# A change to a kernel

A Trainium2 kernel in Tile for eight cores. Each change is traced through the code before it is run; then its result is given, and at the end why.

## The inputs

From the reference program:

~~~python
D_MODEL = 1024
BATCH = 1
SEQ = 1024
DEPTH = 1
ATT_HEADS = 16
ATT_KV_HEADS = 4
ATT_GROUP = ATT_HEADS // ATT_KV_HEADS
ATT_HEAD_DIM = 64
WINDOW = 128
DN_HEADS = 8
DN_HEAD_DIM = 128
CONV_K = 4
CHUNK = 64
D_FF = 4 * D_MODEL
ATT_Q_W = ATT_HEADS * ATT_HEAD_DIM
ATT_KV_W = ATT_KV_HEADS * ATT_HEAD_DIM
DN_W = DN_HEADS * DN_HEAD_DIM
IN_SPLITS = (ATT_Q_W, ATT_KV_W, ATT_KV_W, DN_W, DN_W, DN_W, DN_W, DN_HEADS, DN_HEADS, D_MODEL, D_MODEL)
D_IN = ATT_Q_W + 2 * ATT_KV_W + 4 * DN_W + 2 * DN_HEADS + 2 * D_MODEL
ALPHA = (2 * DEPTH) ** 0.25
BETA_INIT = (8 * DEPTH) ** -0.25
LN_EPS = 1e-5
RMS_EPS = 1e-6
ADA_SCALE = 0.2
kernel_name = "hybrid_swa_sink_gdn_parallel_deepnorm_adaln"
_drawn_inputs = setup_float32
def setup_float32(seed: int = 0) -> dict:
    key = jax.random.key(0)
    ks = jax.random.split(key, 24)
    nrm = jax.random.normal
    L, D = DEPTH, D_MODEL
    dt = jnp.exp(jax.random.uniform(ks[8], (L, DN_HEADS), minval=np.log(1e-3), maxval=np.log(1e-1)))
    return {
        "x": nrm(ks[0], (BATCH, SEQ, D), jnp.float32),
        "c": nrm(ks[1], (BATCH, D), jnp.float32),
        "w_ada": nrm(ks[2], (L, D, 6 * D), jnp.float32) * (ADA_SCALE * D ** -0.5),
        "b_ada": nrm(ks[3], (L, 6 * D), jnp.float32) * 0.01,
        "w_in": nrm(ks[4], (L, D, D_IN), jnp.float32) * D ** -0.5,
        "conv_w": nrm(ks[5], (L, CONV_K, 3 * DN_W), jnp.float32) * CONV_K ** -0.5,
        "a_log": jnp.log(jax.random.uniform(ks[6], (L, DN_HEADS), minval=1.0, maxval=16.0)),
        "dt_bias": dt + jnp.log(-jnp.expm1(-dt)),
        "sinks": nrm(ks[7], (L, ATT_HEADS), jnp.float32),
        "dn_norm_w": 1.0 + 0.02 * nrm(ks[9], (L, DN_HEAD_DIM), jnp.float32),
        "w_oa": nrm(ks[10], (L, ATT_Q_W, D), jnp.float32) * ATT_Q_W ** -0.5,
        "w_ob": nrm(ks[11], (L, DN_W, D), jnp.float32) * DN_W ** -0.5,
        "w_out": nrm(ks[12], (L, D, D), jnp.float32) * (BETA_INIT * D ** -0.5),
        "ln1_g": 1.0 + 0.02 * nrm(ks[13], (L, D), jnp.float32),
        "ln1_b": 0.02 * nrm(ks[14], (L, D), jnp.float32),
        "w_ff1": nrm(ks[15], (L, D, D_FF), jnp.float32) * D ** -0.5,
        "b_ff1": 0.02 * nrm(ks[16], (L, D_FF), jnp.float32),
        "w_ff2": nrm(ks[17], (L, D_FF, D), jnp.float32) * (BETA_INIT * D_FF ** -0.5),
        "b_ff2": 0.02 * nrm(ks[18], (L, D), jnp.float32),
        "ln2_g": 1.0 + 0.02 * nrm(ks[19], (L, D), jnp.float32),
        "ln2_b": 0.02 * nrm(ks[20], (L, D), jnp.float32),
    }
def setup_float32(seed=0):
    import zlib
    import numpy as np
    out = dict(_drawn_inputs(seed))
    spreads = {}
    factors = {'b_ada': 4.918,
     'sinks': 200.0,
     'dn_norm_w': 24.949,
     'ln1_b': 2.77,
     'b_ff1': 4.669,
     'b_ff2': 4.067,
     'ln2_g': 22.849,
     'ln2_b': 23.695,
     'w_oa': 4.531,
     'ln1_g': 2.677}
    for name, (base, spread) in spreads.items():
        noise = np.random.default_rng([zlib.crc32(name.encode()), seed]).standard_normal(out[name].shape)
        drawn = base * np.exp(spread * noise) if base else spread * noise
        out[name] = __import__('jax').numpy.asarray(drawn.astype(out[name].dtype))
    for name, factor in factors.items():
        out[name] = (out[name] * factor).astype(out[name].dtype)
    return out
def setup_inputs():
    return {k: jnp.asarray(v).astype(jnp.bfloat16) for k, v in setup_float32(0).items()}
~~~

## The kernel

This version passes the check below. Parts that the changes do not touch are left out, as marked.

~~~python
import numpy as np
import ml_dtypes
from concourse import mybir
from concourse.replica_groups import get_cc_xor_peer_info
import concourse.bass as bass
import concourse.tile as tile
BF = mybir.dt.bfloat16
F32 = mybir.dt.float32
AF = mybir.ActivationFunctionType
ALU = mybir.AluOpType
AX = mybir.AxisListType
G = [list(range(8))]
ALPHA = 2.0 ** 0.25
P = 128
def input_shard_spec():
    a = ("core_a", "core_b", "hbm")
    return {
        "w_ada": (None, a, None),
        "c": (None, a),
        "sinks": (None, a),
        "a_log": (None, a),
        "dt_bias": (None, a),
    }
def _constants():
    i = np.arange(P)[:, None]
    j = np.arange(P)[None, :]
# ... lines 27 to 42 left out
def kernel(tc, ins, outs):
    nc = tc.nc
    pid = nc.partition_id()
    kv = pid // 2
    x, w_in, w_ada = ins["x"][0], ins["w_in"][0], ins["w_ada"][0]
    cst_dram = nc.inline_tensor(_constants(), name="cmats")
    def bc(ap, n):
        return ap.unsqueeze(2).to_broadcast([ap.shape[0], ap.shape[1], n])
    def bcm(ap, n):
        return ap.unsqueeze(1).to_broadcast([ap.shape[0], n, ap.shape[1]])
    def after(a, b, sync=True):
        cls = mybir.DependencyClass.Sync if sync else mybir.DependencyClass.NoSync
        tc.add_manual_dep(a.ins, b.ins.name, mybir.DependencyInfo(cls, mybir.DependencyReason.DATA), reason="order")
    cpool = tc.tile_pool(name="const", bufs=1)
    bpool = tc.tile_pool(name="big", bufs=1)
    ppool = tc.tile_pool(name="psum", bufs=1, space=bass.MemoryType.PSUM)
    with cpool as cp, bpool as bp, ppool as ps:
        def mm():
            return dict(tag="mm", bufs=2)
        def tr():
            return dict(tag="tr", bufs=2)
        def at():
            return dict(tag="at", bufs=2)
        K = 1024
        def big(shape, name, off, dt=BF):
            return bp.tile(list(shape), dt, name=name, offset=int(off * K))
        uT = big([P, 8, 1024], "uT", 0)
        wT = big([P, 8, 512], "wT", 16)
        wA = big([P, 8, P], "wA", 24)
        wB = big([P, 8, 144], "wB", 30)
        xr = [big([P, 2, 1024], f"xr{b}", 33 + 4 * b) for b in range(4)]
        wada = big([P, 6144], "wada", 49)
        dgw = big([P, 12, P], "dgw", 61)
        wg = [big([P, 8, 512], f"wg{i}", off) for i, off in enumerate((80, 88, 49, 112))]
        woa = big([P, 8, 1024], "woa", 64)
        wob = big([P, 8, 1024], "wob", 80)
        cb = cp.tile([P, 1], BF, name="cb")
        pack = cp.tile([P, P], BF, name="pack")
        pack2 = cp.tile([P, P], BF, name="pack2")
        nc.vector.memset(pack[:], 0.0)
        nc.vector.memset(pack2[:], 0.0)
        with tc.manual_schedule(engines={mybir.EngineType.SP}):
# ... lines 85 to 88 left out
            nc.scalar.dma_start(out=pack[0:12, :], in_=cwv[:, bass.ds(pid * P, P)])
            def load_x(j):
                return nc.sync.dma_start(out=xr[j][:], in_=x[j * 256:(j + 1) * 256, :].rearrange("(b p) d -> p b d", p=P))
            load_x(0)
            load_x(1)
            winv = w_in.rearrange("(k p) c -> p k c", p=P)
            T_OFF = {"k": 2560, "q": 1536, "v": 3584, "a": 0}
            T_IDX = {"k": 0, "q": 1, "v": 2, "a": 3}
            def load_T(t):
                i = T_IDX[t]
                return nc.sync.dma_start(out=wT[:, :, i * P:(i + 1) * P], in_=winv[:, :, bass.ds(pid * P + T_OFF[t], P)])
            ident = cp.tile([P, P], BF, name="ident")
            ones = cp.tile([P, P], BF, name="ones")
# ... lines 102 to 105 left out
            mhalf = cp.tile([P, 16], F32, name="mhalf")
            nc.gpsimd.memset(mhalf[:], -0.5)
            cm = cp.tile([P, 1280], BF, name="cm")
            MASK = {l: cm[:, (l - 1) * 64:l * 64] for l in range(2, 6)}
# ... lines 110 to 112 left out
            cth = cp.tile([P, 1], F32, name="cth")
            cact = cp.tile([P, 1], BF, name="cact")
# ... lines 115 to 117 left out
            mod = cp.tile([P, 48], F32, name="mod")
            def mod_partial(t0, t1, nm):
                n = t1 - t0
                pm = ps.tile([P, n], F32, name="pm" + nm, **tr())
                for t in range(t0, t1):
                    nc.tensor.matmul(pm[:, t - t0:t - t0 + 1], lhsT=wada[:, t * P:(t + 1) * P], rhs=cact[:], start=True, stop=True)
                part = cp.tile([P, n], F32, name="modp" + nm)
                return part, nc.vector.tensor_copy(part[:], pm[:])
            def mod_reduce(t0, t1, nm, part):
                gat = cp.tile([P, 8, t1 - t0], F32, name="modg" + nm)
                with tc.collective(replica_groups=G, shared_outs=[gat[:]], sems=1) as cc:
                    inc = cc.remote_dma_broadcast_einops(gat[:], part[:], remote_sem=cc.sems[0], repeat="R p f -> S p R f")
                    cc.wait_inc(cc.sems[0], inc, acquire=[gat[:]])
                return nc.vector.tensor_reduce(mod[:, t0:t1], gat[:].rearrange("p r f -> p f r"), axis=AX.X, op=ALU.add)
            part, part_done = mod_partial(0, 16, "a")
# ... lines 133 to 140 left out
            sml = cp.tile([P, 4], BF, name="sml")
# ... lines 142 to 149 left out
            nc.sync.dma_start(out=pack2[8:16, :], in_=ins["ln1_b"][0].rearrange("(a b) -> a b", b=P))
            nc.sync.dma_start(out=pack2[16:48, :], in_=ins["b_ff1"][0].rearrange("(a b) -> a b", b=P))
            nc.sync.dma_start(out=pack2[48:49, :], in_=ins["dn_norm_w"][:, :])
            nc.sync.dma_start(out=wada[:, 2048:6144], in_=w_ada[:, 2048:6144])
            for i in (0, 1, 3):
                last_load = nc.sync.dma_start(out=wg[i][:], in_=winv[:, :, 5648 + 512 * i:6160 + 512 * i])
        XT = (dict(tag="c0"), dict(tag="c1"), at(), at())
        def x_transposes(hf):
            tiles = []
            for kp in range(4):
                xt = ps.tile([P, 2, 512], BF, name=f"xt{hf}{kp}", **(XT[kp] if hf == 0 or kp > 1 else tr()))
                for b in range(4):
                    for kk in range(2):
                        k = 2 * kp + kk
                        nc.tensor.transpose(xt[:, kk, b * P:(b + 1) * P], xr[2 * hf + b // 2][:, b % 2, k * P:(k + 1) * P], ident[:])
                tiles.append(xt)
            return tiles
        packT = cp.tile([P, 60], F32, name="packT")
        pk = ps.tile([P, P], BF, name="pk", **tr())
# ... lines 169 to 171 left out
        mod1 = cp.tile([P, 8], F32, name="mod1")
        nc.vector.tensor_scalar(mod1[:], in0=packT[:, 20:28], scalar1=1.0, scalar2=None, op0=ALU.add)
        nc.vector.tensor_tensor(mod[:, 0:8], in0=mod[:, 0:8], in1=packT[:, 12:20], op=ALU.add)
        mod_done = nc.vector.tensor_tensor(mod[:, 8:16], in0=mod[:, 8:16], in1=mod1[:], op=ALU.add)
        def u_evac(hf, tiles):
            for k in range(8):
                src = tiles[k // 2][:, k % 2, :]
                dst = uT[:, k, hf * 512:(hf + 1) * 512]
                if k not in (1, 4, 6):
                    last = nc.vector.tensor_scalar(dst, in0=src, scalar1=mod[:, 8 + k:9 + k], scalar2=mod[:, k:k + 1], op0=ALU.mult, op1=ALU.add)
                else:
                    nc.scalar.activation(dst, src, AF.Identity, bias=mod[:, k:k + 1], scale=mod[:, 8 + k:9 + k])
            return last
        u_evac(0, xts)
        u_done = u_evac(1, x_transposes(1))
        def CW(t, j):
            return dgw[:, j * 3 + {"q": 0, "k": 1, "v": 2}[t], :]
        nc.gpsimd.tensor_tensor(out=dgw[:], in0=bcm(ident[:], 12), in1=bc(packT[:, 0:12], P), op=ALU.mult)
        gG = cp.tile([P, 2048], BF, name="gG")
        uTo = cp.tile([P, 8, P], BF, name="uTo")
        gt = {"g1": big([P, 1024], "gtg1", 26), "g2": cp.tile([P, 1024], BF, name="gtg2")}
        gt_rows = []
        obT = cp.tile([P, 8, P], BF, name="obT")
        oaT = cp.tile([P, 8, P], BF, name="oaT")
        with tc.tile_pool(name="ph1", bufs=1) as wp:
            EOFF = {"sqk": 45.5, "sqq": 45.5, "qz": 96, "kT2": 100}
            def w2(name, shape=(P, 8, P)):
                if name in EOFF:
                    return big(shape, name, EOFF[name])
                return wp.tile(list(shape), BF, name=name, tag={"glhs": "gl", "dge": "gl", "Kb": "kb", "vb": "kb", "KbT": "kbt", "ATm": "kbt"}.get(name, name))
            Mbd, Moff, Tf = w2("Mbd"), w2("Moff"), w2("Tf")
            TTb = [[w2(f"TTb{q}{i}", (P, 4, P)) for i in range(2)] for q in range(2)]
            qz = w2("qz", (P, 2, 1024))
            for t in (Mbd, Moff, Tf, qz):
                nc.vector.memset(t[:], 0.0)
            def proj_T(t, hf):
                i = T_IDX[t]
                p = ps.tile([P, 512], F32, name=f"pj{t}{hf}", **mm())
                for k in range(8):
                    nc.tensor.matmul(p[:], lhsT=wT[:, k, i * P:(i + 1) * P], rhs=uT[:, k, hf * 512:(hf + 1) * 512], start=(k == 0), stop=(k == 7))
                return p
            def conv_silu(t):
                slot = {"k": 0, "q": 1, "v": 0}[t]
                xc = big([P, 1027], "xc" + t, 41 + 2.03125 * slot)
                th = big([P, 1024], "th" + t, 33 + 4 * slot, F32)
                h = w2("h" + t, (P, 1024))
                nc.gpsimd.memset(xc[:, 0:3], 0.0)
                for hf in range(2):
                    p = proj_T(t, hf)
                    nc.scalar.activation(xc[:, 3 + hf * 512:3 + (hf + 1) * 512], p[:], AF.Copy)
                    y = ps.tile([P, 512], F32, name=f"y{t}{hf}", **(XT[hf] if t == "k" else mm()))
                    for j in range(4):
                        nc.tensor.matmul(y[:], lhsT=CW(t, j), rhs=xc[:, hf * 512 + j:hf * 512 + j + 512], start=(j == 0), stop=(j == 3))
                    s = slice(hf * 512, (hf + 1) * 512)
                    nc.scalar.activation(th[:, s], y[:], AF.Tanh, scale=0.5)
                    nc.vector.scalar_tensor_tensor(h[:, s], in0=th[:, s], scalar=1.0, in1=y[:], op0=ALU.add, op1=ALU.mult)
                return h
            def inv_norm(h, nm, mul):
                sq = w2("sq" + nm, (P, 1024))
                nc.vector.tensor_tensor(sq[:], in0=h[:], in1=h[:], op=ALU.mult)
                pss = ps.tile([P, 8], F32, name="ss" + nm, **tr())
                for n in range(8):
                    nc.tensor.matmul(pss[:, n:n + 1], lhsT=sq[:, n * P:(n + 1) * P], rhs=ones[:, 0:1], start=True, stop=True)
                r = wp.tile([P, 8], F32, name="r" + nm)
                nc.vector.tensor_scalar(r[:], in0=pss[:], scalar1=mul, scalar2=4e-6 * mul, op0=ALU.mult, op1=ALU.add)
                ri = wp.tile([P, 8], F32, name="ri" + nm)
                return ri, nc.gpsimd.tensor_tensor(out=ri[:], in0=r[:], in1=mhalf[:, 0:8], op=ALU.pow), r
# ... lines 239 to 242 left out
            kdI = wp.tile([P, 8, 256], BF, name="kdI")
            addT = wp.tile([P, 8, 256], BF, name="addT")
            H0, H1 = slice(0, 64), slice(64, 128)
            for q in range(2):
                Q = slice(4 * q, 4 * q + 4)
                pkr = ps.tile([P, 4, P], BF, name=f"pkr{q}", **tr())
# ... lines 249 to 252 left out
            for q in range(2):
                Q = slice(4 * q, 4 * q + 4)
                pt = ps.tile([P, 4, P], BF, name=f"pkTh{q}", **tr())
# ... lines 256 to 260 left out
            ba = wp.tile([P, 8, 16], F32, name="ba")
            for b0, nb in ((0, 3), (3, 3), (6, 2)):
                pb = ps.tile([P, 3, 144], F32, name=f"pb{b0}", **mm())
# ... lines 264 to 270 left out
            smf = wp.tile([P, 4], F32, name="smf")
            after(nc.vector.tensor_copy(smf[:], sml[:]), u_done, sync=False)
            nsink = wp.tile([P, 2], F32, name="nsink")
            nc.vector.tensor_scalar(nsink[:], in0=smf[:, 2:4], scalar1=-1.0, scalar2=None, op0=ALU.mult)
            bsel = wp.tile([P, 8, 2], F32, name="bsel")
            nc.vector.tensor_copy(bsel[:, :, 0:1], ba[:, :, bass.ds(pid, 1)])
            nc.vector.tensor_copy(bsel[:, :, 1:2], ba[:, :, bass.ds(pid + 8, 1)])
            beta = wp.tile([P, 8], F32, name="beta")
            nc.scalar.activation(beta[:], bsel[:, :, 0], AF.Tanh, scale=0.5)
            nc.vector.tensor_scalar(beta[:], in0=beta[:], scalar1=1.0, scalar2=0.5, op0=ALU.add, op1=ALU.mult)
            ea = wp.tile([P, 1], F32, name="ea")
            nc.scalar.activation(ea[:], smf[:, 0:1], AF.Exp)
            sz = wp.tile([P, 8], F32, name="sz")
            az = wp.tile([P, 8], F32, name="az")
# ... lines 285 to 289 left out
            gb = wp.tile([P, 8], BF, name="gb")
            nc.vector.tensor_scalar(gb[:], in0=sz[:], scalar1=ea[:, 0:1], scalar2=-1.0, op0=ALU.mult, op1=ALU.mult)
            nb_ = wp.tile([P, 24], F32, name="nb_")
            nc.vector.tensor_scalar(nb_[:, 0:8], in0=beta[:], scalar1=-1.0, scalar2=None, op0=ALU.mult)
            nc.vector.tensor_scalar(nb_[:, 16:24], in0=beta[:], scalar1=0.5, scalar2=None, op0=ALU.mult)
            for q in range(2):
                Q = slice(4 * q, 4 * q + 4)
                nc.vector.tensor_tensor(Kb[:, Q, :], in0=Kh[:, Q, :], in1=bc(nb_[:, 4 * q:4 * q + 4], P), op=ALU.mult)
                pt = ps.tile([P, 4, P], BF, name=f"pkTb{q}", **tr())
# ... lines 299 to 301 left out
            pg = ps.tile([P, 16], F32, name="pg", **tr())
            after(nc.tensor.matmul(pg[:, 0:8], lhsT=triU, rhs=gb[:], start=True, stop=True), kb_last, sync=False)
            nc.tensor.matmul(pg[:, 8:16], lhsT=ones[:], rhs=gb[:], start=True, stop=True)
            gc = wp.tile([P, 24], F32, name="gc")
            nc.vector.tensor_copy(gc[:, 0:16], pg[:])
            nc.vector.tensor_tensor(gc[:, 16:24], in0=gc[:, 8:16], in1=gc[:, 0:8], op=ALU.subtract)
            eg = wp.tile([P, 24], F32, name="eg")
            nc.scalar.activation(eg[:], gc[:], AF.Exp)
            egb = wp.tile([P, 16], BF, name="egb")
# ... lines 311 to 313 left out
            DT = w2("DT")
            for q in range(2):
                pd = ps.tile([P, 4, P], F32, name=f"pd{q}", **tr())
# ... lines 317 to 321 left out
            for q in range(2):
                Q = slice(4 * q, 4 * q + 4)
                pM = ps.tile([P, 4, P], F32, name=f"pM{q}", **tr())
# ... lines 325 to 330 left out
            packT2 = cp.tile([P, 49], F32, name="packT2")
            pk2 = ps.tile([P, P], BF, name="pk2", **tr())
# ... lines 333 to 336 left out
            for nm, t0 in (("g1", 16), ("g2", 40)):
                gtb = wp.tile([P, 8], BF, name="gtb" + nm)
# ... lines 339 to 341 left out
                for q in range(2):
                    def emit(nm=nm, q=q, dg=dg):
                        pgt = ps.tile([P, 512], F32, name=f"pgt{nm}{q}", **tr())
                        nc.tensor.matmul(pgt[:], lhsT=ones[:], rhs=dg[:, 4 * q:4 * q + 4, :].rearrange("p a b -> p (a b)"), start=True, stop=True)
                        nc.scalar.activation(gt[nm][:, q * 512:(q + 1) * 512], pgt[:], AF.Identity, bias=1.0)
                    gt_rows.append(emit)
            ATm = w2("ATm")
            lt, AT, A = [], [], []
            for q in range(2):
                Q = slice(4 * q, 4 * q + 4)
# ... lines 352 to 354 left out
                lp = ps.tile([P, 4, 64], F32, name=f"lp{q}", **tr())
                for i in range(4):
                    nc.tensor.matmul(lp[:, i, :], lhsT=Mbd[:, 4 * q + i, :], rhs=identc, start=True, stop=True)
                t = wp.tile([P, 4, 64], BF, name=f"A{q}", tag=f"Pe{q}", bufs=2)
                nc.vector.tensor_tensor(t[:], in0=lp[:], in1=bcm(mask4, 4), op=ALU.mult)
                A.append(t)
            for q in range(2):
                xp = ps.tile([P, 4, 64], F32, name=f"xp{q}", **tr())
# ... lines 363 to 366 left out
                X1 = wp.tile([P, 4, 64], BF, name=f"X1{q}", tag=f"Pe{q}", bufs=2)
                nc.scalar.activation(X1[:], xp[:], AF.Copy)
                a = ps.tile([P, 4, 64], F32, name=f"lt{q}", tag=f"c{q}")
# ... lines 370 to 373 left out
            for l in range(1, 6):
                for q in range(2):
                    Te = wp.tile([P, 4, 2, 64], BF, name=f"Te{l}{q}", tag=f"Te{q}", bufs=2)
                    nc.scalar.activation(Te[:], lt[q][:].unsqueeze(2).to_broadcast([P, 4, 2, 64]), AF.Copy)
                    W = ps.tile([P, 512], F32, name=f"W{l}{q}", **tr())
# ... lines 379 to 384 left out
                    Pe = wp.tile([P, 4, 64], BF, name=f"Pe{l}{q}", tag=f"Pe{q}", bufs=2)
# ... lines 386 to 394 left out
                    else:
                        Q = slice(4 * q, 4 * q + 4)
                        nc.gpsimd.tensor_copy(Tf[H0, Q, H0], Te[H0, :, 0, :])
                        nc.gpsimd.tensor_copy(Tf[H1, Q, H1], Te[H1, :, 0, :])
                        t6 = ps.tile([P, 4, 64], F32, name=f"t6{q}", **tr())
                        for i in range(4):
                            nc.tensor.matmul(t6[:, i, :], lhsT=TTe[:, i, :], rhs=Pe[:, i, :], start=True, stop=True)
                        nc.scalar.activation(Tf[H1, Q, H0], t6[H1, :, :], AF.Copy)
            for hf in range(2):
                p = proj_T("a", hf)
                for h in range(2):
                    nc.scalar.activation(qz[64 * h:64 * h + 64, h, hf * 512:(hf + 1) * 512], p[64 * h:64 * h + 64, :], AF.Copy, scale=-0.125)
            kT2 = w2("kT2", (P, 1024))
            pkt = ps.tile([P, 8, P], BF, name="pkt", **at())
# ... lines 409 to 412 left out
            mx = wp.tile([P, 16], F32, name="mx")
            den = wp.tile([P, 16], F32, name="den")
            es = wp.tile([P, 16], F32, name="es")
            for n in range(8):
# ... lines 417 to 419 left out
                sc = ps.tile([P, 2, 256], F32, name=f"sc{n}", **at())
# ... lines 421 to 436 left out
                pT = wp.tile([P, 4, P], BF, name="pT", tag="pT", bufs=2)
# ... lines 438 to 444 left out
            poa = ps.tile([P, 8, P], BF, name="poa", **at())
# ... lines 446 to 450 left out
            hq = conv_silu("q")
            _, _, rq2 = inv_norm(hq, "q", 128.0)
            eq = wp.tile([P, 8], F32, name="eq")
            nc.vector.tensor_scalar(eq[:], in0=rq2[:], scalar1=128e-6, scalar2=None, op0=ALU.mult)
            hv = conv_silu("v")
            zs = wp.tile([P, 8, P], BF, name="zs")
            for q in range(2):
                pA = ps.tile([P, 4, P], F32, name=f"pA{q}", **mm())
# ... lines 459 to 462 left out
                thz = big([P, 4, P], f"thz{q}", 57 + 2 * q, F32)
                nc.scalar.activation(thz[:], pA[:], AF.Tanh, scale=0.5)
                nc.vector.scalar_tensor_tensor(zs[:, 4 * q:4 * q + 4, :], in0=thz[:], scalar=1.0, in1=pA[:], op0=ALU.add, op1=ALU.mult)
            nc.gpsimd.tensor_copy(uTo[:], uT[:, :, bass.ds(pid * P, P)])
            def gate(c, tag):
                pgg = ps.tile([P, 512], F32, name=f"pgg{c}", **tag)
                for k in range(8):
                    nc.tensor.matmul(pgg[:], lhsT=uTo[:, k, :], rhs=wg[c][:, k, :], start=(k == 0), stop=(k == 7))
                nc.scalar.activation(gG[:, c * 512:(c + 1) * 512], pgg[:], AF.Tanh, scale=0.5)
            gate(0, dict(tag="c0"))
            gate(1, dict(tag="c1"))
            nc.gpsimd.tensor_tensor(out=kdI[:, :, 0:P], in0=Kh[:], in1=bc(eg[:, 16:24], P), op=ALU.mult)
            nc.gpsimd.tensor_tensor(out=nkbg[:], in0=Kh[:], in1=bc(nb_[:, 8:16], P), op=ALU.mult)
            for q in range(2):
                pI = ps.tile([P, 4, P], F32, name=f"pI{q}", **mm())
                for i in range(4):
                    n = 4 * q + i
                    nc.tensor.matmul(pI[:, i, :], lhsT=KhT[:, n, :], rhs=hq[:, n * P:(n + 1) * P], start=True, stop=True)
                nc.vector.tensor_tensor(kdI[:, 4 * q:4 * q + 4, P:256], in0=pI[:], in1=DT[:, 4 * q:4 * q + 4, :], op=ALU.mult)
            dge = w2("dge")
            for out_, col in ((dge[:], 0), (addT[:, :, 0:P], 8)):
                after(nc.gpsimd.tensor_tensor(out=out_, in0=bcm(ident[:], 8), in1=bc(egb[:, col:col + 8], P), op=ALU.mult), rk_done, sync=False)
            for q in range(2):
                pe = ps.tile([P, 4, P], F32, name=f"pe{q}", **mm())
                nc.tensor.matmul(pe[:], lhsT=ones[:], rhs=dge[:, 4 * q:4 * q + 4, :], start=True, stop=True)
                nc.vector.tensor_tensor(addT[:, 4 * q:4 * q + 4, P:256], in0=pe[:], in1=hq[:, q * 512:(q + 1) * 512].rearrange("p (n c) -> p n c", c=P), op=ALU.mult)
            pvr = ps.tile([P, 8, P], BF, name="pvr", **mm())
            for n in range(8):
                nc.tensor.transpose(pvr[:, n, :], hv[:, n * P:(n + 1) * P], ident[:])
            vb = w2("vb")
            nc.vector.tensor_tensor(vb[:], in0=pvr[:], in1=bc(nb_[:, 16:24], P), op=ALU.mult)
            XY = wp.tile([P, 8, 256], BF, name="XY")
            AQ = wp.tile([P, 8, 256], BF, name="AQ")
            for j in range(4):
                px = ps.tile([P, 2, 256], F32, name=f"px{j}", **tr())
                for i in range(2):
                    n = 2 * j + i
                    nc.tensor.matmul(px[:, i, :], lhsT=Tf[:, n, :], rhs=kdI[:, n, :], start=True, stop=True)
                nc.scalar.activation(XY[:, 2 * j:2 * j + 2, :], px[:], AF.Copy)
                pa = ps.tile([P, 2, 256], F32, name=f"pa{j}", **at())
                for i in range(2):
                    n = 2 * j + i
                    nc.tensor.matmul(pa[:, i, :], lhsT=nkbg[:, n, :], rhs=XY[:, n, :], start=True, stop=True)
                nc.vector.tensor_tensor(AQ[:, 2 * j:2 * j + 2, :], in0=pa[:], in1=addT[:, 2 * j:2 * j + 2, :], op=ALU.add)
            obr = wp.tile([P, 8, P], BF, name="obr")
            po = []
            for q in range(2):
                t = ps.tile([P, 4, P], F32, name=f"po{q}", tag=f"c{q}")
# ... lines 511 to 514 left out
            S = None
            for n in range(8):
                if n > 0:
                    nc.tensor.matmul(po[n // 4][:, n % 4, :], lhsT=AQ[:, n, P:256], rhs=S[:], start=False, stop=True, skip_group_check=True)
                if n < 7:
                    pS = ps.tile([P, P], F32, name=f"pS{n}", **tr())
# ... lines 521 to 523 left out
                    S = wp.tile([P, P], BF, name=f"S{n}", tag="S", bufs=2)
                    nc.scalar.activation(S[:], pS[:], AF.Copy)
            ms = wp.tile([P, 8], F32, name="ms")
            fo = wp.tile([P, 8], F32, name="fo")
            nwh = wp.tile([P, 1], F32, name="nwh")
            nc.vector.tensor_scalar(nwh[:], in0=packT2[:, 48:49], scalar1=0.5 * 128.0 ** 0.5, scalar2=None, op0=ALU.mult)
            junk = wp.tile([P, P], F32, name="junk")
            for n0, n1 in ((0, 4), (4, 6), (6, 8)):
# ... lines 532 to 536 left out
                pob = ps.tile([P, n1 - n0, P], BF, name=f"pob{n0}", **tr())
                for n in range(n0, n1):
                    nc.vector.scalar_tensor_tensor(obr[:, n, :], in0=po[n // 4][:, n % 4, :], scalar=fo[:, n:n + 1], in1=zs[:, n, :], op0=ALU.mult, op1=ALU.mult)
                for n in range(n0, n1):
                    nc.tensor.transpose(pob[:, n - n0, :], obr[:, n, :], ident[:])
                nc.scalar.activation(obT[:, sl, :], pob[:], AF.Copy, scale=nwh[:, 0:1])
        oaG = cp.tile([P, 8, P], BF, name="oaG")
        obG = cp.tile([P, 8, P], BF, name="obG")
        pairs = ((oaT, oaG), (obT, obG))
        with tc.collective(replica_groups=G, shared_outs=[dst[:] for _, dst in pairs], sems=2) as cc:
            for i, (src, dst) in enumerate(pairs):
                inc = cc.remote_dma_broadcast_einops(dst[:], src[:], remote_sem=cc.sems[i], rearrange="R p S f -> S p R f")
                trig = cc.last_trigger
                cc.wait_inc(cc.sems[i], inc, acquire=[dst[:]])
        chain = [last_load]
        def ld(out, in_, hold=True):
            d = nc.sync.dma_start(out=out, in_=in_)
            after(d, chain[0], sync=False)
            chain[0] = d
            if hold:
                tc.add_manual_dep(d.ins, getattr(trig, "ins", trig).name, mybir.DependencyInfo(mybir.DependencyClass.Sync, mybir.DependencyReason.DATA), reason="order")
        def load_w(w, nm, hold):
            v = ins[nm][0].rearrange("(k p) d -> p k d", p=P)
            for i in range(2):
                ld(w[:, 4 * i:4 * i + 4, :], v[:, 4 * i:4 * i + 4, :], hold)
        wout = big([P, 8, 1024], "wout", 96)
        with tc.tile_pool(name="ph2", bufs=1, reuse_waits="tile") as wp:
            wff1, wff2 = [None] * 8, [None] * 8
            w1v = ins["w_ff1"][0].rearrange("(k p) f -> p k f", p=P)
            w2v = ins["w_ff2"][0].rearrange("(k p) d -> p k d", p=P)
            def load_ff(kind, i, off, hold=True):
                nm = f"wff{kind}{i}"
                shape = [P, 8, 512] if kind == 1 else [P, 4, 1024]
                t = wp.tile(shape, BF, name=nm) if off is None else big(shape, nm, off)
                (wff1 if kind == 1 else wff2)[i] = t
                for h in range(2):
                    if kind == 1:
                        ld(t[:, 4 * h:4 * h + 4, :], w1v[:, 4 * h:4 * h + 4, i * 512:(i + 1) * 512], hold)
                    else:
                        ld(t[:, 2 * h:2 * h + 2, :], w2v[:, 4 * i + 2 * h:4 * i + 2 * h + 2, :], hold)
            load_w(woa, "w_oa", False)
            ld(wg[2][:], winv[:, :, 6672:7184], False)
            load_ff(2, 1, 16, False)
            load_ff(1, 1, 41, False)
            load_ff(2, 0, 33, False)
            load_w(wob, "w_ob", False)
            load_w(wout, "w_out", True)
            xo = big([P, 1024], "xo", 59)
            ld(xo[:], x[bass.ds(pid * P, P), :])
            load_ff(1, 0, 112)
            for kind, i, off in ((1, 2, None), (2, 2, None)):
                load_ff(kind, i, off)
            for kind, i, off in ((1, 3, 0), (2, 3, None), (1, 4, 8), (2, 4, 24),
                                 (1, 5, 64), (2, 5, 72), (1, 6, 80), (2, 6, 88), (1, 7, 96), (2, 7, 104)):
                load_ff(kind, i, off)
            rows = {}
            for i, nm in enumerate(("ln1_g", "ln1_b", "b_ff2", "ln2_g", "ln2_b")):
                rows[nm] = big([P, 1024], "row_" + nm, 49 + 2 * i)
                ld(rows[nm][:], ins[nm][:, :].to_broadcast([P, 1024]))
            for k in range(8):
                eng = nc.gpsimd if k in (3, 7) else nc.vector
                eng.tensor_tensor(out=wout[:, k, :], in0=wout[:, k, :], in1=gt["g1"][:], op=ALU.mult)
            A2 = wp.tile([P, 8], F32, name="A2")
            B2 = wp.tile([P, 8], F32, name="B2")
            s2p = wp.tile([P, 8], F32, name="s2p")
# ... lines 602 to 605 left out
            ta = wp.tile([P, 1024], BF, name="ta", tag="t0")
            tb = wp.tile([P, 1024], BF, name="tb", tag="t1")
            for yi, (og, w, dst, go, tg) in enumerate(((oaG, woa, ta, 0, at), (obG, wob, tb, 1024, mm))):
                if yi:
                    gate(2, mm())
                    gate(3, mm())
                for q in range(2):
                    py = ps.tile([P, 512], F32, name=f"py{go}{q}", **tg())
# ... lines 614 to 616 left out
            bg = wp.tile([P, 1024], F32, name="bg")
            nc.gpsimd.tensor_tensor(out=bg[:], in0=gt["g2"][:], in1=rows["b_ff2"][:], op=ALU.mult)
            mT = wp.tile([P, 8, P], BF, name="mT", tag="t2")
            for q in range(2):
                s = slice(q * 512, (q + 1) * 512)
                pmt = ps.tile([P, 4, P], BF, name=f"pmt{q}", **tr())
# ... lines 623 to 627 left out
            r1 = wp.tile([P, 1024], F32, name="r1", tag="rr")
            BS = nc.vector.BN_STATS_DIM
            st = wp.tile([P, 2, BS], F32, name="st")
            def layer_norm_stats(mv, st):
                nc.vector.bn_aggr(mv[:, 0:2], st[:])
                nc.vector.tensor_scalar(mv[:, 2:3], in0=mv[:, 1:2], scalar1=1e-5, scalar2=None, op0=ALU.add)
                nc.gpsimd.tensor_tensor(out=mv[:, 2:3], in0=mv[:, 2:3], in1=mhalf[:, 0:1], op=ALU.pow)
            pw = [ps.tile([P, 512], F32, name=f"pw{q}", tag=f"c{q}") for q in range(2)]
# ... lines 636 to 639 left out
            warm = ps.tile([P, 512], F32, name="warm", **mm())
# ... lines 641 to 646 left out
            mv = wp.tile([P, 4], F32, name="mv")
            layer_norm_stats(mv, st)
            nrm = wp.tile([P, 1024], BF, name="nrm")
            u2T = wp.tile([P, 8, P], BF, name="u2T")
            for q in range(2):
                s = slice(q * 512, (q + 1) * 512)
                nc.vector.tensor_scalar(nrm[:, s], in0=r1[:, s], scalar1=mv[:, 0:1], scalar2=mv[:, 2:3], op0=ALU.subtract, op1=ALU.mult)
                pn = ps.tile([P, 4, P], BF, name=f"pn{q}", **tr())
# ... lines 655 to 663 left out
            pf = [ps.tile([P, 512], F32, name="pf0", tag="c0"), ps.tile([P, 256], F32, name="pf1", tag="c1"), ps.tile([P, 256], F32, name="pf2", **at())]
            hT = []
            for f4 in range(8):
                ph = ps.tile([P, 4, P], F32, name=f"ph{f4}", **(tr() if f4 % 2 else mm()))
# ... lines 668 to 670 left out
                if f4 % 2 == 0:
                    hT.append(wp.tile([P, 8, P], BF, name=f"hT{f4}", tag=f"t{f4 // 2}"))
                rl = wp.tile([P, 4, P], F32, name="rl", tag="rl", bufs=2)
# ... lines 674 to 687 left out
            r2 = wp.tile([P, 1024], F32, name="r2", tag="rr")
            st2 = wp.tile([P, 4, BS], F32, name="st2")
# ... lines 690 to 695 left out
            mv2 = wp.tile([P, 4], F32, name="mv2")
            layer_norm_stats(mv2, st2)
            yo = cp.tile([P, 1024], BF, name="yo")
# ... lines 699 to 701 left out
            yt = wp.tile([P, 512], BF, name="yt")
# ... lines 703 to 711 left out
            with tc.collective(replica_groups=G, shared_outs=[yG[:]], sems=4) as cc:
                for arm in tc.SwitchCoreId([mybir.EngineType.Pool]):
# ... lines 714 to 718 left out
                    else:
                        cc.wait_entry_barrier(synchronizes=[yG[:]])
                        n = [bin(get_cc_xor_peer_info(arm.logical + d, d, node_id_4=arm.node_id_4).peer_dma_mask).count("1") for d in range(8)]
                        for h, s in enumerate(yh):
                            cc.wait_inc(cc.sems[2 * h], sum(n[1:4]), acquire=[yG[:, 1:4, s]])
                            cc.wait_inc(cc.sems[2 * h + 1], sum(n[4:8]), acquire=[yG[:, 4:8, s]])
            for s in yh:
                nc.sync.dma_start(out=ov[:, 1:4, s], in_=yG[:, 1:4, s])
                nc.scalar.dma_start(out=ov[:, 4:8, s], in_=yG[:, 4:8, s])
~~~

## The check

Each version is built for the chip and then run in the instruction-level simulator with its race detector on. The run must end, and the outputs must be finite and agree with the reference within bounds. A version can fail by a data race, a semaphore race, a deadlock, NaN or inf, wrong values, a read of memory that it has not written, or a refusal by the build. The simulator fills memory that was never written with NaN and refuses most reads of bytes that still belong to an earlier tile. Tile gives a tile its slot at its first write; tiles of one tag take their slots in the order in which the code first writes them, while other ready work may be reordered; a deadlock over slots is found when the kernel is built.

## Change 1, to the kernel above

~~~diff
--- before.py
+++ after.py
@@ -73,7 +73,7 @@
         xr = [big([P, 2, 1024], f"xr{b}", 33 + 4 * b) for b in range(4)]
         wada = big([P, 6144], "wada", 49)
         dgw = big([P, 12, P], "dgw", 61)
-        wg = [big([P, 8, 512], f"wg{i}", off) for i, off in enumerate((80, 88, 49, 112))]
+        wg = [big([P, 8, 512], f"wg{i}", off) for i, off in enumerate((49, 112, 16, 33))]
         woa = big([P, 8, 1024], "woa", 64)
         wob = big([P, 8, 1024], "wob", 80)
         cb = cp.tile([P, 1], BF, name="cb")
@@ -151,7 +151,7 @@
             nc.sync.dma_start(out=pack2[16:48, :], in_=ins["b_ff1"][0].rearrange("(a b) -> a b", b=P))
             nc.sync.dma_start(out=pack2[48:49, :], in_=ins["dn_norm_w"][:, :])
             nc.sync.dma_start(out=wada[:, 2048:6144], in_=w_ada[:, 2048:6144])
-            for i in (0, 1, 3):
+            for i in (1,):
                 last_load = nc.sync.dma_start(out=wg[i][:], in_=winv[:, :, 5648 + 512 * i:6160 + 512 * i])
         XT = (dict(tag="c0"), dict(tag="c1"), at(), at())
         def x_transposes(hf):
@@ -194,11 +194,11 @@
         obT = cp.tile([P, 8, P], BF, name="obT")
         oaT = cp.tile([P, 8, P], BF, name="oaT")
         with tc.tile_pool(name="ph1", bufs=1) as wp:
-            EOFF = {"sqk": 45.5, "sqq": 45.5, "qz": 96, "kT2": 100}
+            EOFF = {"qz": 96, "kT2": 100, "hk": 120, "Kb": 122, "KbT": 124, "ATm": 124, "Kh": 126, "Moff": 128, "TTb00": 130, "TTb01": 131, "TTb10": 132, "TTb11": 133, "Mbd": 134, "vb": 61}
             def w2(name, shape=(P, 8, P)):
                 if name in EOFF:
                     return big(shape, name, EOFF[name])
-                return wp.tile(list(shape), BF, name=name, tag={"glhs": "gl", "dge": "gl", "Kb": "kb", "vb": "kb", "KbT": "kbt", "ATm": "kbt"}.get(name, name))
+                return wp.tile(list(shape), BF, name=name, tag={"glhs": "gl", "dge": "gl", "sqk": "obr", "sqq": "obr"}.get(name, name))
             Mbd, Moff, Tf = w2("Mbd"), w2("Moff"), w2("Tf")
             TTb = [[w2(f"TTb{q}{i}", (P, 4, P)) for i in range(2)] for q in range(2)]
             qz = w2("qz", (P, 2, 1024))
@@ -212,8 +212,10 @@
                 return p
             def conv_silu(t):
                 slot = {"k": 0, "q": 1, "v": 0}[t]
-                xc = big([P, 1027], "xc" + t, 41 + 2.03125 * slot)
-                th = big([P, 1024], "th" + t, 33 + 4 * slot, F32)
+                if t == "k":
+                    xc = big([P, 1027], "xc" + t, 106)
+                else:
+                    xc = wp.tile([P, 2048], BF, name="xc" + t, tag={"q": "AQ", "v": "XY"}[t])
                 h = w2("h" + t, (P, 1024))
                 nc.gpsimd.memset(xc[:, 0:3], 0.0)
                 for hf in range(2):
@@ -223,8 +225,9 @@
                     for j in range(4):
                         nc.tensor.matmul(y[:], lhsT=CW(t, j), rhs=xc[:, hf * 512 + j:hf * 512 + j + 512], start=(j == 0), stop=(j == 3))
                     s = slice(hf * 512, (hf + 1) * 512)
-                    nc.scalar.activation(th[:, s], y[:], AF.Tanh, scale=0.5)
-                    nc.vector.scalar_tensor_tensor(h[:, s], in0=th[:, s], scalar=1.0, in1=y[:], op0=ALU.add, op1=ALU.mult)
+                    th = big([P, 512], f"th{t}{hf}", 33 + 4 * slot + 2 * hf, F32)
+                    nc.scalar.activation(th[:], y[:], AF.Tanh, scale=0.5)
+                    nc.vector.scalar_tensor_tensor(h[:, s], in0=th[:], scalar=1.0, in1=y[:], op0=ALU.add, op1=ALU.mult)
                 return h
             def inv_norm(h, nm, mul):
                 sq = w2("sq" + nm, (P, 1024))
@@ -341,7 +344,7 @@
                 nc.gpsimd.tensor_tensor(out=dg[:], in0=bcm(ident[:], 8), in1=bc(gtb[:], P), op=ALU.mult)
                 for q in range(2):
                     def emit(nm=nm, q=q, dg=dg):
-                        pgt = ps.tile([P, 512], F32, name=f"pgt{nm}{q}", **tr())
+                        pgt = ps.tile([P, 512], F32, name=f"pgt{nm}{q}", **at())
                         nc.tensor.matmul(pgt[:], lhsT=ones[:], rhs=dg[:, 4 * q:4 * q + 4, :].rearrange("p a b -> p (a b)"), start=True, stop=True)
                         nc.scalar.activation(gt[nm][:, q * 512:(q + 1) * 512], pgt[:], AF.Identity, bias=1.0)
                     gt_rows.append(emit)
@@ -400,6 +403,44 @@
                         for i in range(4):
                             nc.tensor.matmul(t6[:, i, :], lhsT=TTe[:, i, :], rhs=Pe[:, i, :], start=True, stop=True)
                         nc.scalar.activation(Tf[H1, Q, H0], t6[H1, :, :], AF.Copy)
+            hq = conv_silu("q")
+            _, _, rq2 = inv_norm(hq, "q", 128.0)
+            eq = wp.tile([P, 8], F32, name="eq")
+            nc.vector.tensor_scalar(eq[:], in0=rq2[:], scalar1=128e-6, scalar2=None, op0=ALU.mult)
+            hv = conv_silu("v")
+            nc.gpsimd.tensor_tensor(out=kdI[:, :, 0:P], in0=Kh[:], in1=bc(eg[:, 16:24], P), op=ALU.mult)
+            nc.gpsimd.tensor_tensor(out=nkbg[:], in0=Kh[:], in1=bc(nb_[:, 8:16], P), op=ALU.mult)
+            for q in range(2):
+                pI = ps.tile([P, 4, P], F32, name=f"pI{q}", **mm())
+                for i in range(4):
+                    n = 4 * q + i
+                    nc.tensor.matmul(pI[:, i, :], lhsT=KhT[:, n, :], rhs=hq[:, n * P:(n + 1) * P], start=True, stop=True)
+                nc.vector.tensor_tensor(kdI[:, 4 * q:4 * q + 4, P:256], in0=pI[:], in1=DT[:, 4 * q:4 * q + 4, :], op=ALU.mult)
+            dge = w2("dge")
+            for out_, col in ((dge[:], 0), (addT[:, :, 0:P], 8)):
+                after(nc.gpsimd.tensor_tensor(out=out_, in0=bcm(ident[:], 8), in1=bc(egb[:, col:col + 8], P), op=ALU.mult), rk_done, sync=False)
+            for q in range(2):
+                pe = ps.tile([P, 4, P], F32, name=f"pe{q}", **mm())
+                nc.tensor.matmul(pe[:], lhsT=ones[:], rhs=dge[:, 4 * q:4 * q + 4, :], start=True, stop=True)
+                nc.vector.tensor_tensor(addT[:, 4 * q:4 * q + 4, P:256], in0=pe[:], in1=hq[:, q * 512:(q + 1) * 512].rearrange("p (n c) -> p n c", c=P), op=ALU.mult)
+            pvr = ps.tile([P, 8, P], BF, name="pvr", **mm())
+            for n in range(8):
+                nc.tensor.transpose(pvr[:, n, :], hv[:, n * P:(n + 1) * P], ident[:])
+            vb = w2("vb")
+            nc.vector.tensor_tensor(vb[:], in0=pvr[:], in1=bc(nb_[:, 16:24], P), op=ALU.mult)
+            XY = wp.tile([P, 8, 256], BF, name="XY")
+            AQ = wp.tile([P, 8, 256], BF, name="AQ")
+            for j in range(4):
+                px = ps.tile([P, 2, 256], F32, name=f"px{j}", **tr())
+                for i in range(2):
+                    n = 2 * j + i
+                    nc.tensor.matmul(px[:, i, :], lhsT=Tf[:, n, :], rhs=kdI[:, n, :], start=True, stop=True)
+                nc.scalar.activation(XY[:, 2 * j:2 * j + 2, :], px[:], AF.Copy)
+                pa = ps.tile([P, 2, 256], F32, name=f"pa{j}", **mm())
+                for i in range(2):
+                    n = 2 * j + i
+                    nc.tensor.matmul(pa[:, i, :], lhsT=nkbg[:, n, :], rhs=XY[:, n, :], start=True, stop=True)
+                nc.vector.tensor_tensor(AQ[:, 2 * j:2 * j + 2, :], in0=pa[:], in1=addT[:, 2 * j:2 * j + 2, :], op=ALU.add)
             for hf in range(2):
                 p = proj_T("a", hf)
                 for h in range(2):
@@ -448,11 +489,6 @@
             nc.scalar.activation(oaT[:], poa[:], AF.Copy)
             for emit in gt_rows:
                 emit()
-            hq = conv_silu("q")
-            _, _, rq2 = inv_norm(hq, "q", 128.0)
-            eq = wp.tile([P, 8], F32, name="eq")
-            nc.vector.tensor_scalar(eq[:], in0=rq2[:], scalar1=128e-6, scalar2=None, op0=ALU.mult)
-            hv = conv_silu("v")
             zs = wp.tile([P, 8, P], BF, name="zs")
             for q in range(2):
                 pA = ps.tile([P, 4, P], F32, name=f"pA{q}", **mm())
@@ -463,47 +499,6 @@
                 thz = big([P, 4, P], f"thz{q}", 57 + 2 * q, F32)
                 nc.scalar.activation(thz[:], pA[:], AF.Tanh, scale=0.5)
                 nc.vector.scalar_tensor_tensor(zs[:, 4 * q:4 * q + 4, :], in0=thz[:], scalar=1.0, in1=pA[:], op0=ALU.add, op1=ALU.mult)
-            nc.gpsimd.tensor_copy(uTo[:], uT[:, :, bass.ds(pid * P, P)])
-            def gate(c, tag):
-                pgg = ps.tile([P, 512], F32, name=f"pgg{c}", **tag)
-                for k in range(8):
-                    nc.tensor.matmul(pgg[:], lhsT=uTo[:, k, :], rhs=wg[c][:, k, :], start=(k == 0), stop=(k == 7))
-                nc.scalar.activation(gG[:, c * 512:(c + 1) * 512], pgg[:], AF.Tanh, scale=0.5)
-            gate(0, dict(tag="c0"))
-            gate(1, dict(tag="c1"))
-            nc.gpsimd.tensor_tensor(out=kdI[:, :, 0:P], in0=Kh[:], in1=bc(eg[:, 16:24], P), op=ALU.mult)
-            nc.gpsimd.tensor_tensor(out=nkbg[:], in0=Kh[:], in1=bc(nb_[:, 8:16], P), op=ALU.mult)
-            for q in range(2):
-                pI = ps.tile([P, 4, P], F32, name=f"pI{q}", **mm())
-                for i in range(4):
-                    n = 4 * q + i
-                    nc.tensor.matmul(pI[:, i, :], lhsT=KhT[:, n, :], rhs=hq[:, n * P:(n + 1) * P], start=True, stop=True)
-                nc.vector.tensor_tensor(kdI[:, 4 * q:4 * q + 4, P:256], in0=pI[:], in1=DT[:, 4 * q:4 * q + 4, :], op=ALU.mult)
-            dge = w2("dge")
-            for out_, col in ((dge[:], 0), (addT[:, :, 0:P], 8)):
-                after(nc.gpsimd.tensor_tensor(out=out_, in0=bcm(ident[:], 8), in1=bc(egb[:, col:col + 8], P), op=ALU.mult), rk_done, sync=False)
-            for q in range(2):
-                pe = ps.tile([P, 4, P], F32, name=f"pe{q}", **mm())
-                nc.tensor.matmul(pe[:], lhsT=ones[:], rhs=dge[:, 4 * q:4 * q + 4, :], start=True, stop=True)
-                nc.vector.tensor_tensor(addT[:, 4 * q:4 * q + 4, P:256], in0=pe[:], in1=hq[:, q * 512:(q + 1) * 512].rearrange("p (n c) -> p n c", c=P), op=ALU.mult)
-            pvr = ps.tile([P, 8, P], BF, name="pvr", **mm())
-            for n in range(8):
-                nc.tensor.transpose(pvr[:, n, :], hv[:, n * P:(n + 1) * P], ident[:])
-            vb = w2("vb")
-            nc.vector.tensor_tensor(vb[:], in0=pvr[:], in1=bc(nb_[:, 16:24], P), op=ALU.mult)
-            XY = wp.tile([P, 8, 256], BF, name="XY")
-            AQ = wp.tile([P, 8, 256], BF, name="AQ")
-            for j in range(4):
-                px = ps.tile([P, 2, 256], F32, name=f"px{j}", **tr())
-                for i in range(2):
-                    n = 2 * j + i
-                    nc.tensor.matmul(px[:, i, :], lhsT=Tf[:, n, :], rhs=kdI[:, n, :], start=True, stop=True)
-                nc.scalar.activation(XY[:, 2 * j:2 * j + 2, :], px[:], AF.Copy)
-                pa = ps.tile([P, 2, 256], F32, name=f"pa{j}", **at())
-                for i in range(2):
-                    n = 2 * j + i
-                    nc.tensor.matmul(pa[:, i, :], lhsT=nkbg[:, n, :], rhs=XY[:, n, :], start=True, stop=True)
-                nc.vector.tensor_tensor(AQ[:, 2 * j:2 * j + 2, :], in0=pa[:], in1=addT[:, 2 * j:2 * j + 2, :], op=ALU.add)
             obr = wp.tile([P, 8, P], BF, name="obr")
             po = []
             for q in range(2):
@@ -540,27 +535,17 @@
                 for n in range(n0, n1):
                     nc.tensor.transpose(pob[:, n - n0, :], obr[:, n, :], ident[:])
                 nc.scalar.activation(obT[:, sl, :], pob[:], AF.Copy, scale=nwh[:, 0:1])
-        oaG = cp.tile([P, 8, P], BF, name="oaG")
-        obG = cp.tile([P, 8, P], BF, name="obG")
-        pairs = ((oaT, oaG), (obT, obG))
-        with tc.collective(replica_groups=G, shared_outs=[dst[:] for _, dst in pairs], sems=2) as cc:
-            for i, (src, dst) in enumerate(pairs):
-                inc = cc.remote_dma_broadcast_einops(dst[:], src[:], remote_sem=cc.sems[i], rearrange="R p S f -> S p R f")
-                trig = cc.last_trigger
-                cc.wait_inc(cc.sems[i], inc, acquire=[dst[:]])
-        chain = [last_load]
-        def ld(out, in_, hold=True):
-            d = nc.sync.dma_start(out=out, in_=in_)
-            after(d, chain[0], sync=False)
-            chain[0] = d
-            if hold:
-                tc.add_manual_dep(d.ins, getattr(trig, "ins", trig).name, mybir.DependencyInfo(mybir.DependencyClass.Sync, mybir.DependencyReason.DATA), reason="order")
-        def load_w(w, nm, hold):
-            v = ins[nm][0].rearrange("(k p) d -> p k d", p=P)
-            for i in range(2):
-                ld(w[:, 4 * i:4 * i + 4, :], v[:, 4 * i:4 * i + 4, :], hold)
-        wout = big([P, 8, 1024], "wout", 96)
-        with tc.tile_pool(name="ph2", bufs=1, reuse_waits="tile") as wp:
+            chain = [last_load]
+            def ld(out, in_, hold=True):
+                d = nc.sync.dma_start(out=out, in_=in_)
+                after(d, chain[0], sync=False)
+                chain[0] = d
+                if hold:
+                    tc.add_manual_dep(d.ins, getattr(trig, "ins", trig).name, mybir.DependencyInfo(mybir.DependencyClass.Sync, mybir.DependencyReason.DATA), reason="order")
+            def load_w(w, nm, hold):
+                v = ins[nm][0].rearrange("(k p) d -> p k d", p=P)
+                for i in range(2):
+                    ld(w[:, 4 * i:4 * i + 4, :], v[:, 4 * i:4 * i + 4, :], hold)
             wff1, wff2 = [None] * 8, [None] * 8
             w1v = ins["w_ff1"][0].rearrange("(k p) f -> p k f", p=P)
             w2v = ins["w_ff2"][0].rearrange("(k p) d -> p k d", p=P)
@@ -575,23 +560,40 @@
                     else:
                         ld(t[:, 2 * h:2 * h + 2, :], w2v[:, 4 * i + 2 * h:4 * i + 2 * h + 2, :], hold)
             load_w(woa, "w_oa", False)
+            load_w(wob, "w_ob", False)
+            ld(wg[0][:], winv[:, :, 5648:6160], False)
+            load_ff(1, 0, 41, False)
+            load_ff(2, 0, 120, False)
             ld(wg[2][:], winv[:, :, 6672:7184], False)
-            load_ff(2, 1, 16, False)
-            load_ff(1, 1, 41, False)
-            load_ff(2, 0, 33, False)
-            load_w(wob, "w_ob", False)
+            load_ff(1, 1, 128, False)
+            ld(wg[3][:], winv[:, :, 7184:7696], False)
+            nc.gpsimd.tensor_copy(uTo[:], uT[:, :, bass.ds(pid * P, P)])
+            def gate(c, tag):
+                pgg = ps.tile([P, 512], F32, name=f"pgg{c}", **tag)
+                for k in range(8):
+                    nc.tensor.matmul(pgg[:], lhsT=uTo[:, k, :], rhs=wg[c][:, k, :], start=(k == 0), stop=(k == 7))
+                nc.scalar.activation(gG[:, c * 512:(c + 1) * 512], pgg[:], AF.Tanh, scale=0.5)
+            gate(0, at())
+            gate(1, at())
+        oaG = cp.tile([P, 8, P], BF, name="oaG")
+        obG = cp.tile([P, 8, P], BF, name="obG")
+        pairs = ((oaT, oaG), (obT, obG))
+        with tc.collective(replica_groups=G, shared_outs=[dst[:] for _, dst in pairs], sems=2) as cc:
+            for i, (src, dst) in enumerate(pairs):
+                inc = cc.remote_dma_broadcast_einops(dst[:], src[:], remote_sem=cc.sems[i], rearrange="R p S f -> S p R f")
+                trig = cc.last_trigger
+                cc.wait_inc(cc.sems[i], inc, acquire=[dst[:]])
+        wout = big([P, 8, 1024], "wout", 96)
+        with tc.tile_pool(name="ph2", bufs=1, reuse_waits="tile") as wp:
             load_w(wout, "w_out", True)
             xo = big([P, 1024], "xo", 59)
             ld(xo[:], x[bass.ds(pid * P, P), :])
-            load_ff(1, 0, 112)
-            for kind, i, off in ((1, 2, None), (2, 2, None)):
-                load_ff(kind, i, off)
-            for kind, i, off in ((1, 3, 0), (2, 3, None), (1, 4, 8), (2, 4, 24),
-                                 (1, 5, 64), (2, 5, 72), (1, 6, 80), (2, 6, 88), (1, 7, 96), (2, 7, 104)):
+            for kind, i, off in ((2, 1, 0), (1, 2, 8), (2, 2, None), (1, 3, None), (2, 3, 16), (1, 4, 33), (2, 4, 49), (1, 5, 112),
+                                 (2, 5, 64), (1, 6, 72), (2, 6, 24), (1, 7, 80), (2, 7, 88)):
                 load_ff(kind, i, off)
             rows = {}
             for i, nm in enumerate(("ln1_g", "ln1_b", "b_ff2", "ln2_g", "ln2_b")):
-                rows[nm] = big([P, 1024], "row_" + nm, 49 + 2 * i)
+                rows[nm] = big([P, 1024], "row_" + nm, 96 + 2 * i)
                 ld(rows[nm][:], ins[nm][:, :].to_broadcast([P, 1024]))
             for k in range(8):
                 eng = nc.gpsimd if k in (3, 7) else nc.vector
@@ -605,10 +607,10 @@
             nc.vector.tensor_tensor(B2[:], in0=B2[:], in1=mod[:, 24:32], op=ALU.add)
             ta = wp.tile([P, 1024], BF, name="ta", tag="t0")
             tb = wp.tile([P, 1024], BF, name="tb", tag="t1")
-            for yi, (og, w, dst, go, tg) in enumerate(((oaG, woa, ta, 0, at), (obG, wob, tb, 1024, mm))):
+            for yi, (og, w, dst, go, tg) in enumerate(((oaG, woa, ta, 0, mm), (obG, wob, tb, 1024, mm))):
                 if yi:
-                    gate(2, mm())
-                    gate(3, mm())
+                    gate(2, at())
+                    gate(3, at())
                 for q in range(2):
                     py = ps.tile([P, 512], F32, name=f"py{go}{q}", **tg())
                     for r in range(8):
~~~

### Trace

1. Hunks, in diff order.
- `wg` offsets become 49, 112, 16, 33 KiB; only `wg[1]` is loaded in the first SP block.
- `EOFF` now places `hk`, `Kb`, `KbT`/`ATm`, `Kh`, `Moff`, four `TTb`, `Mbd` at 120–136 and `vb` at 61. `sqk`/`sqq` take tag `obr`.
- `conv_silu`: `xck` at 106, `xcq` on tag `AQ`, `xcv` on tag `XY`; `th` becomes two half tiles.
- `pgt` moves from PSUM tag `tr` to `at`.
- The q/v convolutions and the XY/AQ block move ahead of `proj_T("a")`; `pa` moves from `at` to `mm`.
- `ld`, `load_w`, `load_ff`, the first weight loads and `gate(0)`, `gate(1)` (now on `at`) move to the end of ph1, before the collective.
- The ff loads get new offsets, the rows sit at 96, `py` of the first arm is on `mm`, and gates 2 and 3 are on `at`.

2. Does `wg[1]` meet an earlier or simultaneous owner? It covers 112–120; the highest new early tiles begin at 120 (`hk`) and `xck` is 106–108.25 at most (1027 elements, 2054 bytes). The `wada` load at 49–61 no longer faces `wg[0]` early, because that load is now `ld(wg[0][:], ...)` in ph1. Columns check: 5648 + 512·0 to 6160, then 6672 to 7184 and 7184 to 7696 for i = 2, 3. These agree with the old formula.

3. The 120–136 area. `hk` 120–122, `Kb` 122–124, `KbT` 124–126, `Kh` 126–128, `Moff` 128–130, `TTb` 130, 131, 132, 133 (each 4·128·2 = 1 KiB), `Mbd` 134–136. No two overlap except `KbT` and `ATm`, which shared a slot before through tag `kbt`. `ATm` must follow the last read of `KbT`; the code creates it after the `pM` block. The reads in between are partly left out, but the order between the two tiles is the former one.

4. `vb` at 61–63 lies over `dgw` (61–64). `dgw` is read by `lhsT=CW(t, j)` in conv k, q and v. The last is the second half of `hv = conv_silu("v")`; `vb` is written from `pvr`, which transposes `hv`, which needs those very `y` matmuls. The data chain itself puts the write after the read.

5. Shared slots in ph1. `xcq` is [P, 2048] bf16 = 4096 bytes, and `AQ` is [P, 8, 256] = 4096 bytes. Elements 0–2 come from the memset, half 0 writes 3–514 and half 1 writes 515–1026. Matmul j of half 0 reads j to j+511, at most 514; half 1 at j = 3 reads 515–1026. Every element read is written. `xcv` precedes `XY`, and `XY` is first written after `px`, well past conv v. The order on tag `obr` is `sqk`, `sqq`, `obr`, and each is consumed by its `pss` matmuls before the next. Does anything needed to free `xcq` wait for `AQ`? Its readers are only the conv matmuls, so no.

6. `th` halves. k: 33–35, 35–37; q: 37–39, 39–41; v: 33–35, 35–37. Each is 512·4 = 2 KiB. The prior owners `xr0`, `xr1` end at the x transposes, which precede `u_evac`, on which the convolutions depend. `thv` follows `thk`, whose reader is the Vector op that makes `hk`. All ordered.

7. Moved block: are its inputs ready? `Tf` is filled in the l = 5 branch just above; `DT`, `eg`, `egb`, `nb_`, `Kh`, `KhT` come from earlier code. The definitions of `nkbg` and `rk_done` fall in left-out lines; nothing printed puts them in the attention part. `hq` precedes `pI`. `mm` use runs pj, y in pairs, then pI0, pI1, pe0, pe1, pvr, pa0–3, then the two `proj_T("a")`. For j = 0, pa0 waits for pvr or pe to be evacuated by Vector, with no dependence on later PE work. `pa` is 2·256·4 = 2048 bytes, one bank. Fine.

8. Tag `at`: pkt, sc0–sc7, poa, four `pgt`, gate 0, gate 1, then gates 2, 3 and `pf2`. `poa` is freed by the `oaT` activation, each `pgt` by its Identity activation, each `pgg` by Tanh. Gate 0 needs `wg[0]` from SP. Tag `mm` later holds the two `pA`, four `py`, `warm`, then even `ph`; all are written in code order. c0 and c1 go from `lt` straight to `po`, whose opening matmuls are partly left out and unchanged.

9. Could the SP chain and gate 0 wait on each other? SP order is: wg1, woa (64–80), wob (80–96), wg0 (49–57, over `wada`), ff1_0 (41–49, over `xr2`, `xr3`), ff2_0 (120–128), wg2 (16–24, over `wT`), ff1_1 (128–136), wg3 (33–41, over `th`). Up to wg0 only `wada`'s readers, the `mod` partials, are waited for. ff2_0 waits for `ATm` and the other tiles there, used at the latest by the recurrence, which does not need gates. wg2 waits for `proj_T("a")`. None waits for a gate. `hold` is False for all of them, so `trig`, bound later in the collective, is not touched too early; from `load_w(wout, "w_out", True)` on it exists. In `load_ff`, `wp` is looked up at call time, and the ph1 calls all have offsets.

10. ph2 loads. Offsets: ff2_1 0–8, ff1_2 8–16 (over `uT`, last read by `uTo` and the left-out part of the `pA` block), ff2_3 16–24 (after gate 2), ff1_4 33–41 (after gate 3), ff2_4 49–57 (after gate 0), ff1_5 112–120 (after gate 1), ff2_5 and ff1_6 over `woa`, ff2_6 24–32 over `wA`, `gtg1`, `wB`, then ff1_7 and ff2_7 over `wob`. No ff tile overlaps another, nor `xo` (59–61). `gtg1` is read by the `wout` scaling, which needs only `wout`, earlier in the chain.

11. Rows at 96–106 lie over `wout` (96–112), and their DMAs stand in the code before `wout` is scaled and multiplied. Is this a write ahead of a read? Tile's release depends on all accessors of `wout`, so the row DMA waits for the output matmuls. Does that path need a row? `bg` reads `rows["b_ff2"]` on GpSimd, after the scaling shares k = 3 and 7. The printed `wout` path uses `gt["g1"]`, `mT` and `pw`; no row appears. The earlier order agrees: ff1_7 and ff2_7 sat at 96 and 104 ahead of the rows in the same chain, so the rows were already behind the same release. No cycle.

12. Operands. Moved GpSimd ops touch only SBUF tiles; `vb` and `addT` take a single PSUM input on Vector. Matmul outputs stay within one bank.

13. Space. bp grows from 120 to 136 KiB. ph1 loses hk 2, kb 2, kbt 2, Kh 2, Moff 2, TTb 4, Mbd 2 = 16 KiB, and `sq`/`xc` reuse existing slots, so it is level. In ph2, pool ff tiles drop from three to two: −8 KiB, so +8 net. The full total cannot be formed, since several tiles are left out. The skill's 208 KiB leaves this phase a residual risk, though ph1 visibly holds more pool tiles than ph2.

14. Weighing. No printed line yields a fault. The riskiest new access is the row load over `wout` at 96; the release of `wout` after its last matmul closes it, with no row needed before that. Next come the unformed ph2 space sum and slot cycles in unseen lines. The forecast is a pass.

Verdict before the run: it passes the check (chance of passing: 75 in 100).

### Result

The version passed the check.

## Why change 1 passed

A near version read memory that it had not written, or went out of bounds:

~~~text
concourse.bass_interp.WorkerFailure: Worker process crashed during simulation: 1 (exit code 1), 2 (exit code 1), 3 (exit code 1), 4 (exit code 1), 5 (exit code 1), 6 (exit code 1), 7 (exit code 1), 8 (exit code 1)
Worker 1 raised RuntimeError: Attempt to read data for sbuf tensor wg0_120 (id: 16) accessed memory that's potentially conflicting with
- wada_118 (line 68, id: 14)
(The other workers' errors are in this exception's `raised`, and on stderr.)
~~~

From that version to this one:

~~~diff
--- before.py
+++ after.py
@@ -536,33 +536,15 @@
                     nc.tensor.transpose(pob[:, n - n0, :], obr[:, n, :], ident[:])
                 nc.scalar.activation(obT[:, sl, :], pob[:], AF.Copy, scale=nwh[:, 0:1])
-            nc.gpsimd.tensor_copy(uTo[:], uT[:, :, bass.ds(pid * P, P)])
-            def gate(c, tag):
-                pgg = ps.tile([P, 512], F32, name=f"pgg{c}", **tag)
-                for k in range(8):
-                    nc.tensor.matmul(pgg[:], lhsT=uTo[:, k, :], rhs=wg[c][:, k, :], start=(k == 0), stop=(k == 7))
-                nc.scalar.activation(gG[:, c * 512:(c + 1) * 512], pgg[:], AF.Tanh, scale=0.5)
-            gate(0, at())
-            gate(1, at())
-        oaG = cp.tile([P, 8, P], BF, name="oaG")
-        obG = cp.tile([P, 8, P], BF, name="obG")
-        pairs = ((oaT, oaG), (obT, obG))
-        with tc.collective(replica_groups=G, shared_outs=[dst[:] for _, dst in pairs], sems=2) as cc:
-            for i, (src, dst) in enumerate(pairs):
-                inc = cc.remote_dma_broadcast_einops(dst[:], src[:], remote_sem=cc.sems[i], rearrange="R p S f -> S p R f")
-                trig = cc.last_trigger
-                cc.wait_inc(cc.sems[i], inc, acquire=[dst[:]])
-        chain = [last_load]
-        def ld(out, in_, hold=True):
-            d = nc.sync.dma_start(out=out, in_=in_)
-            after(d, chain[0], sync=False)
-            chain[0] = d
-            if hold:
-                tc.add_manual_dep(d.ins, getattr(trig, "ins", trig).name, mybir.DependencyInfo(mybir.DependencyClass.Sync, mybir.DependencyReason.DATA), reason="order")
-        def load_w(w, nm, hold):
-            v = ins[nm][0].rearrange("(k p) d -> p k d", p=P)
-            for i in range(2):
-                ld(w[:, 4 * i:4 * i + 4, :], v[:, 4 * i:4 * i + 4, :], hold)
-        wout = big([P, 8, 1024], "wout", 96)
-        with tc.tile_pool(name="ph2", bufs=1, reuse_waits="tile") as wp:
+            chain = [last_load]
+            def ld(out, in_, hold=True):
+                d = nc.sync.dma_start(out=out, in_=in_)
+                after(d, chain[0], sync=False)
+                chain[0] = d
+                if hold:
+                    tc.add_manual_dep(d.ins, getattr(trig, "ins", trig).name, mybir.DependencyInfo(mybir.DependencyClass.Sync, mybir.DependencyReason.DATA), reason="order")
+            def load_w(w, nm, hold):
+                v = ins[nm][0].rearrange("(k p) d -> p k d", p=P)
+                for i in range(2):
+                    ld(w[:, 4 * i:4 * i + 4, :], v[:, 4 * i:4 * i + 4, :], hold)
             wff1, wff2 = [None] * 8, [None] * 8
             w1v = ins["w_ff1"][0].rearrange("(k p) f -> p k f", p=P)
@@ -586,4 +568,22 @@
             load_ff(1, 1, 128, False)
             ld(wg[3][:], winv[:, :, 7184:7696], False)
+            nc.gpsimd.tensor_copy(uTo[:], uT[:, :, bass.ds(pid * P, P)])
+            def gate(c, tag):
+                pgg = ps.tile([P, 512], F32, name=f"pgg{c}", **tag)
+                for k in range(8):
+                    nc.tensor.matmul(pgg[:], lhsT=uTo[:, k, :], rhs=wg[c][:, k, :], start=(k == 0), stop=(k == 7))
+                nc.scalar.activation(gG[:, c * 512:(c + 1) * 512], pgg[:], AF.Tanh, scale=0.5)
+            gate(0, at())
+            gate(1, at())
+        oaG = cp.tile([P, 8, P], BF, name="oaG")
+        obG = cp.tile([P, 8, P], BF, name="obG")
+        pairs = ((oaT, oaG), (obT, obG))
+        with tc.collective(replica_groups=G, shared_outs=[dst[:] for _, dst in pairs], sems=2) as cc:
+            for i, (src, dst) in enumerate(pairs):
+                inc = cc.remote_dma_broadcast_einops(dst[:], src[:], remote_sem=cc.sems[i], rearrange="R p S f -> S p R f")
+                trig = cc.last_trigger
+                cc.wait_inc(cc.sems[i], inc, acquire=[dst[:]])
+        wout = big([P, 8, 1024], "wout", 96)
+        with tc.tile_pool(name="ph2", bufs=1, reuse_waits="tile") as wp:
             load_w(wout, "w_out", True)
             xo = big([P, 1024], "xo", 59)
~~~

The easiest place to break is `wg[0]`. It now sits at offset 49, on the bytes of `wada`, and is no longer loaded in the first SP block, where only `for i in (1,):` remains. Its data comes solely from `ld(wg[0][:], winv[:, :, 5648:6160], False)`.

In the near version the ph1 pool body held `gate(0, at())`, whose matmul reads `rhs=wg[c][:, k, :]`, ahead of the lines that define `ld` and issue the loads. A read traced before any write of `wg0` has no load to depend on, and the bytes still belong to `wada`. The message says this: reading `wg0_120` conflicts with `wada_118`. The message and the check's rule on bytes of an earlier tile decide the case.

The passing version issues `ld(wg[0][:], ...)` first and calls `gate(0, at())` after `ld(wg[3][:], ...)`, so the matmuls depend on the load, and the load on the release of `wada`. `gate(1)` was safe either way, since `wg[1]` is loaded in the SP block.

The move needs `ld` to work before the collective. Those ph1 loads pass `hold` False, so `trig`, bound later, is not touched; the first held load is `load_w(wout, "w_out", True)`, after it.

On a chip. No chip run of this version is shown, and a pass in the simulator leaves that open.

The trace in hindsight. The forecast was right. Step 9 comes nearest: it places the `wg[0]` load in SP order and notes "Gate 0 needs `wg[0]` from SP" (step 8), but asks only about a cycle and never states that the load must stand before `gate(0, at())` in the code. That is the real risk, and step 14 names the rows over `wout` instead. Step 13's sums hold: the ph1 pool gives up 16 KiB as bp grows by 16, with `vb` and `ATm` counted in the tags they shared, and the pool ff tiles of ph2 drop from three to two (ff1_2, ff2_2, ff2_3 to ff2_2, ff1_3). Two wordings are loose without changing the forecast. Step 2 says that `wada` "no longer" faces `wg[0]`, but `wg[0]` stood at 80 before the change and comes onto those bytes only with it. Step 8's list for tag `at` leaves out the x-transpose tiles that `XT[2]` and `XT[3]` put there before `pkt`. The pass settles the open space doubt and the slot cycles. Steps 7 and 8 rested on left-out lines.

To carry over. When a tile's load moves later in the code and its offset lands on another tile's bytes, check that the load is written in the code before the first read, not only that the queue order has no cycle.
